# A change to a kernel

A Trainium2 kernel in raw Bass. Each change is traced through the code before it is run; then its result is given, and at the end why.

## The inputs

From the reference program:

~~~python
D_MODEL = 1024
BATCH = 1
SEQ = 512
DEPTH = 2
MEM_LEN = 256
Q_BLOCK = 128
NSA_Q_BLOCK = 32
N_BUCKETS = 32
MAX_DISTANCE = 128
RMS_EPS = 1e-6
ROPE_THETA = 10000.0
NEG_INF = -1e30
D_FF = 2816
A_HEADS = 8
A_KV = 2
A_GRP = A_HEADS // A_KV
A_DH = 64
CMP_LEN = 32
CMP_STRIDE = 16
SLC_LEN = 64
SLC_TOP = 16
WIN = 512
FORCE_BONUS = 1e3
B_HEADS = 8
B_DH = 64
IDX_HEADS = 8
IDX_DH = 32
IDX_TOPK_MAX = 256
C_HEADS = 8
C_Q_RANK = 256
C_KV_RANK = 128
C_DN = 64
C_DR = 32
C_DV = 64
D_HEADS = 4
D_DH = 64
D_DV = 128
X_HEADS = 4
X_DH = 128
N_BIAS_HEADS = A_HEADS + B_HEADS + D_HEADS
EV_SIZES = (A_HEADS * A_DH, 6 * A_KV * A_DH, 3 * A_HEADS,
            B_HEADS * B_DH, B_DH, B_DH, IDX_HEADS * IDX_DH, IDX_DH, IDX_HEADS)
EV_IN = sum(EV_SIZES)
EV_OUT = A_HEADS * A_DH + B_HEADS * B_DH
OD_SIZES = (C_Q_RANK, C_KV_RANK, C_DR, D_HEADS * 2 * D_DH, D_HEADS * 2 * D_DH, D_HEADS * D_DV)
OD_IN = sum(OD_SIZES)
OD_OUT = C_HEADS * C_DV + D_HEADS * D_DV
~~~

The reference program's inputs, by name, type and shape:

~~~text
x: float32 [1, 512, 1024]
mem: float32 [1, 256, 1024]
rel_bias_table: float32 [32, 20]
norm_pre: float32 [2, 4, 1024]
norm_post: float32 [2, 4, 1024]
mem_norm: float32 [2, 1024]
ffn_wg: float32 [2, 2, 1024, 2816]
ffn_wu: float32 [2, 2, 1024, 2816]
ffn_wd: float32 [2, 2, 2816, 1024]
ev_w_in: float32 [1, 1024, 2240]
ev_cmp_pe: float32 [1, 2, 32, 64]
ev_cmp_w: float32 [1, 2, 32, 64, 64]
ev_w_out: float32 [1, 1024, 1024]
od_w_in: float32 [1, 1024, 1952]
od_q_norm: float32 [1, 256]
od_kv_norm: float32 [1, 128]
od_w_uq: float32 [1, 256, 768]
od_w_ukv: float32 [1, 128, 1024]
od_lambda: float32 [1, 4, 64]
od_subln: float32 [1, 128]
od_w_out: float32 [1, 1024, 1024]
xa_wq: float32 [2, 1024, 512]
xa_wkv: float32 [2, 1024, 1024]
xa_wo: float32 [2, 512, 1024]
~~~

## The kernel

This version passes the check below. Parts that the changes do not touch are left out, as marked.

~~~python
import math
import numpy as np
import concourse.bass as bass
from concourse import mybir
F32, F32R, BF16, I32 = mybir.dt.float32, mybir.dt.float32r, mybir.dt.bfloat16, mybir.dt.int32
ACT, ALU = mybir.ActivationFunctionType, mybir.AluOpType
P = 128
D, T, MEM, DFF, DEPTH = 1024, 512, 256, 2816, 2
KC = D // P
NT = T // P
MT = MEM // P
FC = DFF // P
BUCKETS, MAX_DIST = 32, 128
A_HEADS, B_HEADS, C_HEADS, D_HEADS, X_HEADS = 8, 8, 8, 4, 4
BIAS_HEADS = A_HEADS + B_HEADS + D_HEADS
DH, IDX_HEADS, IDX_DH, TOPK = 64, 8, 32, 128
# ... lines 17 to 19 left out
DN, DR, DV = 64, 32, 128
# ... lines 21 to 24 left out
LINE = T + P - 1
# ... lines 26 to 28 left out
R = 4
HALF = (slice(0, T // 2), slice(T // 2, T))
# ... lines 31 to 80 left out
def build(nc, a):
    UNIT, CHUNK, N_UNITS = plan()
# ... lines 83 to 99 left out
    w_hi = [keep.put(f"w_hi{j}", [P, KC * P], F32R) for j in range(R)]
    w_lo = [keep.put(f"w_lo{j}", [P, KC * P], F32R) for j in range(R)]
# ... lines 102 to 108 left out
    step = [keep.put(f"step{j}", [P, T], F32) for j in range(2)]
# ... lines 110 to 115 left out
    rs = keep.put("rsqrt_tmp", [P, 4, 16], F32)
# ... lines 117 to 163 left out
    cq_hi = m.put("cq_hi", [P, 2, T], F32R)
    cq_lo = m.put("cq_lo", [P, 2, T], F32R)
    ckv_hi = m.put("ckv_hi", [P, T], F32R)
    ckv_lo = m.put("ckv_lo", [P, T], F32R)
# ... lines 168 to 174 left out
    diff_o = m.put("diff_o", [P, D_HEADS, T], F32)
    diff_sq = m.put("diff_sq", [P, D_HEADS, T], F32)
    od_y = Region(at).put("od_y", [P, KC, T], F32)
    n = Region(at_od)
    mla_v = n.put("mla_v", [P, NT, T], F32)
    mla_q = n.put("mla_q", [P, C_HEADS, T], F32)
    mla_k = n.put("mla_k", [P, C_HEADS, T], F32)
# ... lines 182 to 200 left out
    line_rows = nc.dram_tensor("bias_line_rows", [BIAS_HEADS, P, LINE + 1], F32, kind="Internal").ap()
    bank = [nc.alloc_psum_tensor(f"bank{b}", [P, 512], F32) for b in range(8)]
    B_STAT, B_RT = 4, 5
    B_T, B_O = (6, 7), (3, 4)
# ... lines 205 to 209 left out
    def bank_of(name, c, half=0):
# ... lines 211 to 215 left out
        return (CHUNK[name] + c) % R
    SQ_SLOTS = [t[:, h] for h in HALF for t in (step[0], step[1], sq[0], sq[1])]
# ... lines 218 to 220 left out
    def post_buf(s, c):
        return (step[0], step[1], sq[0], sq[1])[c - 4] if len(HALVED[s]) > 1 else sq[1]
    B_S = [(0, 1, 2) if n == 3 else (0, 1, 2, 5) for n in range(5)]
    sems = {}
    def sem(name):
        sems.setdefault(name, nc.alloc_semaphore(name))
        return sems[name]
# ... lines 228 to 230 left out
    split_done = sem("split_done")
    unit_done = sem("unit_done")
    chunk_out = sem("chunk_out")
# ... lines 234 to 241 left out
    rsqrt_done = sem("rsqrt_done")
# ... lines 243 to 246 left out
    half_done = sem("half_done")
    half_copied = sem("half_copied")
    last_sq = sem("last_sq")
    hi_done = sem("hi_done")
    lo_done = sem("lo_done")
    dve_done = sem("dve_done")
    turned = sem("turned")
# ... lines 254 to 259 stand in the diff
    q_lo_done = sem("q_lo_done")
    cmp_x_done = sem("cmp_x_done")
    qk_done = sem("qk_done")
    logit_done = sem("logit_done")
    exp_done = sem("exp_done")
    probT_done = sem("probT_done")
    probT_copied = sem("probT_copied")
    pv_done = sem("pv_done")
    coef_done = sem("coef_done")
    scaled = sem("scaled")
    idx_done = sem("idx_done")
    relu_done = sem("relu_done")
    idx_added = sem("idx_added")
    cmp_zero = sem("cmp_zero")
    cmp_done = sem("cmp_done")
    pad_zero = sem("pad_zero")
    gate_exp = sem("gate_exp")
# ... lines 277 to 282 stand in the diff
    diff_out = sem("diff_out")
    sub_sq = sem("sub_sq")
    sub_turned = sem("sub_turned")
    sub_normed = sem("sub_normed")
    sub_hi = sem("sub_hi")
    sub_lo = sem("sub_lo")
    const_in = sem("const_in")
# ... lines 290 to 296 left out
    SQ = {}
    n_sq = n_stat = n_rs = n_rt = n_cp = 0
    for kind, k in [("pre", 0), ("post", 1), ("pre", 1), ("mem", 0), ("post", 2), ("pre", 2), ("post", 3), ("pre", 3),
                    ("post", 4), ("pre", 4), ("post", 5), ("pre", 5), ("cq", 0), ("ckv", 0), ("sub", 0), ("mem", 1),
                    ("post", 6), ("pre", 6), ("post", 7), ("pre", 7), ("post", 8)]:
        SQ[kind, k] = dict(sq=n_sq, stat=n_stat, rs=n_rs, rt=n_rt, cp=n_cp)
        halved = kind in ("pre", "post") and k in HALVED
        pieces = (1 + (kind == "post")) if halved else 1
        n_sq += {"cq": 2, "ckv": 1, "sub": 0}.get(kind, 8)
# ... lines 306 to 308 left out
        n_rt += pieces * (kind != "sub")
# ... lines 310 to 321 left out
    SPLIT, n_split = {}, 0
    for name, k in [("pre0", 8), ("pre1", 16), ("ev_o", 8), ("mem0", 8), ("pre2", 8), ("xo0", 4), ("pre3", 16),
                    ("pre4", 16), ("pre5", 16), ("cq", 2), ("ckv", 1), ("od_o", C_HEADS), ("mem1", 8), ("pre6", 8),
                    ("xo1", 4), ("pre7", 16)]:
        SPLIT[name] = n_split
# ... lines 327 to 336 left out
    def kind_of(job):
        phase, (kind, h, i) = job
        w = P * (i + 1)
        q = slice(P * i, P * i + P)
        off = T - P - P * i
        s = dict(blocks=i + 1, rows=P, w=w, mask=None, k_lo=None, scale=-DH ** -0.5)
        s.update(opens=True, closes=True, turns=True)
        if kind == "cmp":
            n = 8 * i + 7
            bias = lambda k: ev_strip[k % 4][:, off + CMP_LEN - 1:off + CMP_LEN + CMP_STRIDE * (n - 1):CMP_STRIDE]
            s.update(w=2 * GC, blocks=1, rows=2 * GC, q=ev[:, QA + h, q], k=kc[:], v=[vc[0:2 * GC, :]],
                     out=(h, slice(0, P), q), closes=False, strip=2 * h + 1,
                     parts=[(GC * g, n, bias(2 * h + g), gates[:, i, 3 * (h + 4 * g):3 * (h + 4 * g) + 1]) for g in range(2)])
            return s
        if kind in ("slc", "win"):
# ... lines 352 to 354 left out
            s.update(q=q_st[k % 4][:, q], k=k_st[n][0][:, 0:w], k_lo=k_st[n][1][:, 0:w], strip=k,
                     v=[v_pad[b][g][:, j, :] for j in range(i + 1)],
                     out=(h % 4, slice(0, P), q), opens=False, closes=n == 3,
                     parts=[(0, w, ev_strip[k % 4][:, off:off + w], gates[:, i, 3 * h + b + 1:3 * h + b + 2])])
        elif kind == "dsa":
            g = A_HEADS + h
            s.update(q=q_st[g % 4][:, q], k=k_st[4][0][:, 0:w], k_lo=k_st[4][1][:, 0:w], strip=g,
                     v=[v_pad[2][h % 2][:, j, :] for j in range(i + 1)],
                     parts=[(0, w, ev_strip[g % 4][:, off:off + w], None)], opens=h % 2 == 0, closes=h % 2 == 1,
                     out=(4 + h // 2, slice(0, P), q), mask=taken_mask[:, i - 1, 0:w] if i else None)
# ... lines 365 to 405 left out
    def up_ready(engine, unit, k):
        if k < 3:
            engine.wait_ge(mla_chunk, 3 * unit + k + 1)
        else:
            engine.wait_ge(unit_done, UNIT["uq"] + unit + 1)
# ... lines 411 to 417 left out
    with nc.Block() as block:
        @block.sync
        def _(sp):
# ... lines 421 to 423 left out
            def load(j, src, cols):
                sp.dma_start(raw[j][:, 0:cols], src).then_inc(raw_loaded[j], 16)
            def load_x(c):
                sp.dma_start(x[:, c, :], a["x"][:, c, :]).then_inc(x_in[c], 16)
            def stream(u0, n, source, first=0, cols=KC * P):
                for k in range(first, n):
                    if (n - k) % R == 0:
                        break
                    if u0 + k >= R:
                        sp.wait_ge(split_done, u0 + k - R + 1)
# ... lines 434 to 437 left out
                with sp.Fori(0, loops) as i:
                    for b in range(R):
                        sp.wait_ge(split_done, R * i + u0 + k + b - R + 1)
                        load((u0 + k + b) % R, source(R * i + k + b), cols)
            def ffn(f):
# ... lines 443 to 451 left out
                with sp.Fori(0, KC // R) as i:
                    for b in range(3 * R):
                        n, part = b // 3, b % 3
                        at, t = P * sum(DOWN_TILES[:part]), P * DOWN_TILES[part]
                        sp.wait_ge(split_done, 3 * R * i + u0 + b - R + 1)
# ... lines 457 to 479 left out
        def _(pool):
# ... lines 481 to 483 left out
            def split(j, cols, u, loaded, free):
                pool.wait_ge(raw_loaded[j], loaded)
                if free is not None:
                    pool.wait_ge(unit_done, free)
                pool.sem_inc(slot_taken, 1)
                pool.tensor_scalar(w_hi[j][:, 0:cols], raw[j][:, 0:cols], 1.0, 0.0, ALU.mult, ALU.add).then_inc(hi_split, 1)
                pool.wait_ge(hi_split, u + 1)
                pool.tensor_tensor(w_lo[j][:, 0:cols], raw[j][:, 0:cols], w_hi[j][:, 0:cols].bitcast(F32),
                                   ALU.subtract).then_inc(split_done, 1)
# ... lines 493 to 536 left out
            def q_parts(k0, k1):
# ... lines 538 to 540 left out
                for k in range(k0, k1):
                    src, hi, lo = q_head(k)
# ... lines 543 to 593 left out
            for n in range(2):
                if n == 1:
# ... lines 596 to 600 left out
                    pool.wait_ge(split_done, UNIT["ukv"] + 1)
                    pool.wait_ge(chunk_out, CHUNK["uq"] + 2)
# ... lines 603 to 613 left out
        def _(pe):
            def product(b, j, tile, hi, lo, first, last, n=T, at=0):
                w, out = slice(P * tile, P * tile + P), bank[b][:, at:at + n]
                pe.matmul(out, w_hi[j][:, w], hi, start=first, stop=False)
                pe.matmul(out, w_hi[j][:, w], lo, start=False, stop=False)
                return pe.matmul(out, w_lo[j][:, w], hi, start=False, stop=last)
            def chunk_of_unit(u, c, j, b, hi, lo, n=T):
                pe.wait_ge(split_done, u + 1)
# ... lines 622 to 624 left out
                mm.then_inc(unit_done, 1)
# ... lines 626 to 642 left out
            def turn_r(key, tiles):
                pe.wait_ge(rsqrt_done, SQ[key]["rs"] + 1)
# ... lines 645 to 647 left out
            def half_sums(s, half):
                key, first = ("post", s), HALVED[s][0]
                pe.wait_ge(sq_added, ADD[key] + first - 1)
                pe.wait_ge(sq_done, SQ[key]["sq"] + first + (half + 1) * len(HALVED[s]) - half)
# ... lines 652 to 661 left out
            def turn_half(s, half):
                pe.wait_ge(rsqrt_done, SQ["post", s]["rs"] + half + 1)
# ... lines 664 to 667 left out
            def post_norm(s, fill=None):
# ... lines 669 to 673 left out
                pe.wait_ge(sq_done, SQ[key]["sq"] + KC)
# ... lines 675 to 678 left out
            def spare_unit(name):
                u, c0 = UNIT[name] + R, CHUNK[name]
                pe.wait_ge(split_done, u + 1)
# ... lines 682 to 684 left out
                mm.then_inc(unit_done, 1)
            def pre_norm(s, name):
                key, u0, c0 = ("pre", s), UNIT[name], CHUNK[name]
                for t in range(2 * KC + LAG[-1]):
                    for k in range(R):
# ... lines 690 to 693 left out
                        if k == 0:
                            pe.wait_ge(hi_done, SPLIT[f"pre{s}"] + i + 1)
                            pe.wait_ge(lo_done, SPLIT[f"pre{s}"] + i + 1)
                        if i == 0:
                            pe.wait_ge(split_done, u0 + k + 1)
# ... lines 699 to 701 left out
                        if i == 2 * KC - 1:
                            mm.then_inc(unit_done, 1)
# ... lines 704 to 707 left out
                    if t == 2 * KC:
                        pe.wait_ge(pre_added, PRE_ADD[s + 1])
                        sums(sq_sum, NT, True, False)
                        pe.wait_ge(sq_done, SQ[key]["sq"] + 2 * KC)
# ... lines 712 to 718 left out
            def pre_norm_by_halves(s, name):
                key, u0, c0 = ("pre", s), UNIT[name], CHUNK[name]
                for half in range(2):
                    for k in range(R):
                        if half == 0:
                            pe.wait_ge(split_done, u0 + k + 1)
                            pe.wait_ge(chunk_out, c0 + k - R + 1)
                        for c in range(4 * half, 4 * half + 4):
                            pe.wait_ge(lo_done, SPLIT[f"pre{s}"] + c + 1)
                            mm = product((c0 + k) % R, (u0 + k) % R, c, h_hi[:, c, :], h_lo[:, c, :], c == 0, c == KC - 1)
                        if half:
                            mm.then_inc(unit_done, 1)
# ... lines 731 to 735 left out
            def first_pre_norm():
                pe.wait_ge(split_done, 1)
                for c in range(KC):
                    pe.wait_ge(lo_done, c + 1)
                    mm = product(0, 0, c, h_hi[:, c, :], h_lo[:, c, :], c == 0, c == KC - 1)
                mm.then_inc(unit_done, 1)
                for k in range(1, R):
# ... lines 743 to 745 left out
                    pe.wait_ge(split_done, k + 1)
                    for c in range(KC):
                        mm = product(k, k, c, h_hi[:, c, :], h_lo[:, c, :], c == 0, c == KC - 1)
                    mm.then_inc(unit_done, 1)
# ... lines 750 to 754 left out
            def ffn(s, f):
# ... lines 756 to 761 left out
                u0, c0 = UNIT[name], CHUNK[name]
                for n in range(KC - 1):
                    for part, tiles in enumerate(DOWN_TILES):
                        u, k0 = u0 + 3 * n + part, sum(DOWN_TILES[:part])
                        pe.wait_ge(split_done, u + 1)
# ... lines 767 to 770 left out
                        for k in range(k0, k0 + tiles):
                            mm = product(bank_of(name, n), u % R, k - k0, act_hi[:, k, :], act_lo[:, k, :],
                                         k == 0, k == FC - 1)
                        mm.then_inc(unit_done, 1)
                for half, t in enumerate(HALF):
                    pe.wait_ge(chunk_out, c0 + (KC - 1 if half else KC - R))
                    for part, tiles in enumerate(DOWN_TILES):
                        u, k0 = u0 + 3 * (KC - 1) + part, sum(DOWN_TILES[:part])
                        pe.wait_ge(split_done, u + 1)
                        for k in range(k0, k0 + tiles):
                            mm = product(bank_of(name, KC - 1, half), u % R, k - k0, act_hi[:, k, t], act_lo[:, k, t], k == 0, k == FC - 1,
# ... lines 782 to 784 left out
                            if half == 1 and k == k0 + tiles - 1:
                                mm.then_inc(unit_done, 1)
# ... lines 787 to 793 left out
            def turn_rows(key, k, src, tiles):
                n = TURN[key] + k
                for i in range(tiles):
                    mm = pe.transpose(bank[B_T[n % 2]][:, P * i:P * i + P], src[:, P * i:P * i + P], ident[:])
                mm.then_inc(turned, 1)
            def attention(phase, hooks={}):
# ... lines 800 to 802 left out
                def logit(s):
                    j, info = j0 + s, infos[s]
                    banks = B_S[phase]
                    if s >= len(banks):
                        pe.wait_ge(logit_done, j - len(banks) + 1)
                    if info["mask"] is not None and JOBS[phase][s][1] == 0:
                        pe.wait_ge(mask_done, JOBS[phase][s][2])
# ... lines 810 to 815 stand in the diff
                        pe.wait_ge(k_lo_pool, 2 * s)
                    if phase == 0 and JOBS[0][s] == ("dsa", 0, 0):
                        pe.wait_ge(k_lo_pool, 9)
                    more = info["mask"] is not None
                    if info["k_lo"] is not None:
                        pe.matmul(out, info["q"], info["k"], start=True, stop=False)
                        mm = pe.matmul(out, info["q"], info["k_lo"], start=False, stop=not more)
# ... lines 823 to 839 left out
                def output(s):
# ... lines 841 to 846 left out
                    if chunk >= 2 and info["opens"] and tokens.start == 0 and features.start == 0:
                        if phase == 2:
                            pe.wait_ge(sub_sq, chunk - 1)
                        else:
                            pe.wait_ge(lo_done, SPLIT[OUT_KEY[phase]] + chunk - 1)
# ... lines 852 to 866 left out
            def out_projection(name, s, mem):
                u0, c0 = UNIT[name], CHUNK[name]
# ... lines 869 to 876 left out
                def fill(share):
                    if share == 0:
                        pe.wait_ge(lo_done, SPLIT[f"mem{mem}"] + KC)
                    for k in MEM_SHARES[share]:
                        u, c = UNIT[f"xkv{mem}"] + k, CHUNK[f"xkv{mem}"] + k
# ... lines 882 to 884 left out
            def even_mixer(s):
                pre_norm(s, "ev_in")
                c0 = CHUNK["ev_in"]
                def half_chunk(c, part):
                    u, b = UNIT["ev_in"] + c, c0 + c
                    if part == 0:
                        pe.wait_ge(split_done, u + 1)
                        pe.wait_ge(chunk_out, b - R + 1)
                    for k in range(4 * part, 4 * part + 4):
                        mm = product(b % R, u % R, k, h_hi[:, k, :], h_lo[:, k, :], k == 0, k == KC - 1)
                    if part:
                        mm.then_inc(unit_done, 1)
# ... lines 897 to 915 left out
                for k, src in enumerate((VS, VW)):
                    pe.wait_ge(chunk_out, c0 + src + 1)
                    turn_rows("ev_v", k, ev[:, src, :], NT)
# ... lines 919 to 934 left out
                pe.wait_ge(lo_done, SPLIT["ev_o"] + KC)
                out_projection("ev_out", s, 0)
            def cross(s, n):
                pre_norm_by_halves(s, f"xq{n}")
                for h in range(X_HEADS):
                    if h >= 2:
                        pe.wait_ge(rows_done, V_ROWS[f"xv{n}"] + h - 1)
                    pe.wait_ge(chunk_out, CHUNK[f"xkv{n}"] + X_HEADS + h + 1)
                    turn_rows(f"xv{n}", h, xkv[:, X_HEADS + h, :], MT)
                pe.wait_ge(rows_done, V_ROWS[f"xv{n}"] + X_HEADS)
                pe.wait_ge(chunk_out, CHUNK[f"xq{n}"] + X_HEADS)
                attention(1 if n == 0 else 4)
                u0, c0 = UNIT[f"xo{n}"], CHUNK[f"xo{n}"]
                pe.wait_ge(lo_done, SPLIT[f"xo{n}"] + X_HEADS)
                for c in range(R):
                    pe.wait_ge(split_done, u0 + c // 2 + 1)
                    pe.wait_ge(chunk_out, c0 + c - R + 1)
                    for k in range(X_HEADS):
                        mm = product((c0 + c) % R, (u0 + c // 2) % R, X_HEADS * (c % 2) + k, h_hi[:, k, :],
                                     h_lo[:, k, :], k == 0, k == X_HEADS - 1)
                    if c % 2:
                        mm.then_inc(unit_done, 1)
                for half, t in enumerate(HALF):
                    for c in range(R, KC):
                        pe.wait_ge(split_done, u0 + c // 2 + 1)
# ... lines 960 to 962 left out
                        for k in range(X_HEADS):
                            mm = product(bank_of(f"xo{n}", c), (u0 + c // 2) % R, X_HEADS * (c % 2) + k, h_hi[:, k, t],
                                         h_lo[:, k, t], k == 0, k == X_HEADS - 1, T // 2, T // 2 * half)
                        mm.then_inc(half_done if half == 0 or c % 2 == 0 else unit_done, 1)
# ... lines 967 to 970 left out
            def odd_mixer(s):
                pre_norm(s, "od_in")
                c0 = CHUNK["od_in"]
                chunks("od_in", 8, R + 1, h_hi, h_lo)
                pe.wait_ge(sq_done, SQ["cq", 0]["sq"] + 2)
# ... lines 976 to 979 left out
                pe.wait_ge(sq_done, SQ["ckv", 0]["sq"] + 1)
                sums(sq[0], NT, True, True).then_inc(stat_done, 1)
                chunks("od_in", OD_IN, 12, h_hi, h_lo)
                pe.wait_ge(mla_ready, 2)
                turn_r(("ckv", 0), NT)
                for h in range(D_HEADS):
                    if h >= 2:
                        pe.wait_ge(rows_done, V_ROWS["dv"] + h - 1)
                    pe.wait_ge(chunk_out, c0 + DVT + h + 1)
# ... lines 989 to 994 stand in the diff
                        n = NT * h + i
# ... lines 996 to 1030 stand in the diff
                    if h:
                        pe.wait_ge(sub_normed, h)
                    for i in range(NT):
                        r = rs[:, 3, NT * h + i:NT * h + i + 1].to_broadcast([P, P])
                        mm = pe.transpose(bank[B_RT][:, P * i:P * i + P], r, ident[:])
                    mm.then_inc(sub_turned, 1)
                attention(3, {SUB_AT * (h + 1): lambda h=h: turn_sub(h) for h in range(D_HEADS)})
                pe.wait_ge(lo_done, SPLIT["od_o"] + C_HEADS)
                pe.wait_ge(sub_lo, D_HEADS)
# ... lines 1040 to 1054 left out
        def _(act):
            def pre_norm_parts(s):
# ... lines 1057 to 1061 left out
                for c in range(KC):
# ... lines 1063 to 1067 left out
                    act.activation(h_hi[:, c, :], x[:, c, :], ACT.Copy, scale=gains[:, g:g + 1]).then_inc(hi_done, 1)
# ... lines 1069 to 1072 left out
            def pre_norm_halves(s, name, y):
                def square(i):
                    half, c = divmod(i, KC)
                    if i == 5:
                        act.wait_ge(stat_done, SQ["post", s]["stat"] + 2)
# ... lines 1078 to 1080 left out
                for i in range(2 * KC):
# ... lines 1082 to 1086 left out
                    act.activation(hi_copy, x[:, c, t], ACT.Copy, scale=gains[:, g:g + 1]).then_inc(hi_copied, 1)
                    act.activation(h_hi[:, c, t], x[:, c, t], ACT.Copy, scale=gains[:, g:g + 1]).then_inc(hi_done, 1)
                    square(i)
                pre_norm_r(s)
            def first_half(s, name, y, c):
                src = bank[bank_of(name, c)][:, HALF[0]]
                act.wait_ge(half_done, HALF0[s] + c - HALVED[s][0] + 1)
                act.activation(post_buf(s, c)[:, HALF[0]], src, ACT.Square).then_inc(sq_done, 1)
                act.activation(y[:, c, HALF[0]], src, ACT.Copy).then_inc(half_copied, 1)
            def last_half(s, name, y, c):
                src = bank[bank_of(name, c, 1)][:, HALF[1]]
                if c % 2:
                    act.wait_ge(unit_done, UNIT[name] + (3 * KC if len(HALVED[s]) == 1 else c // 2 + 1))
                else:
                    act.wait_ge(half_done, HALF0[s] + 4 + (c - 4) // 2 + 1)
                act.activation(post_buf(s, c)[:, HALF[1]], src, ACT.Square).then_inc(last_sq if c == KC - 1 else sq_done, 1)
                act.activation(y[:, c, HALF[1]], src, ACT.Copy).then_inc(chunk_out, 1)
            def pre_norm_r(s):
                act.wait_ge(r_turned, SQ["pre", s]["rt"] + 1)
                act.activation(r_sb[:], bank[B_RT][:], ACT.Copy).then_inc(r_copied, 1)
# ... lines 1107 to 1109 left out
            def squares(s, name, y, n0=0, n1=KC):
                key = ("post", s)
                last_unit = UNIT[name] + LAST_UNITS[name.rstrip("0123")]
                for c in range(n0, n1):
                    src = y[:, c, :]
                    if c == KC - 1:
                        act.wait_ge(unit_done, last_unit)
                        src = bank[(CHUNK[name] + c) % R][:]
                    else:
                        act.wait_ge(chunk_out, CHUNK[name] + c + 1)
                    if c >= 3:
                        act.wait_ge(sq_added, ADD[key] + c - 2)
                    act.activation((sq_sum if c == 0 else sq[c % 2])[:], src, ACT.Square).then_inc(sq_done, 1)
# ... lines 1123 to 1142 left out
            def copy_rows(key, k, dst, tiles):
                n = TURN[key] + k
                act.wait_ge(turned, n + 1)
                src = bank[B_T[n % 2]][:, 0:P * tiles].rearrange("p (i t) -> p i t", i=tiles)
                act.activation(dst, src, ACT.Copy).then_inc(rows_done, 1)
            def copy_half(key, k, dst, frm, to):
                n = TURN[key] + k
                act.wait_ge(turned, n + 1)
                src = bank[B_T[n % 2]][:].rearrange("p (i t) -> p i t", i=NT)[:, :, frm:frm + DH]
                return act.activation(dst[:, :, to:to + DH], src, ACT.Copy)
            def load_strip(phase, k):
                heads, bufs, strip_in, _ = STRIPS[phase]
                src = bass.AP(line_rows.tensor, P * (LINE + 1) * heads[k] + P - 1, [[LINE, P], [1, T]])
                act.dma_start(bufs[k % len(bufs)][:], src).then_inc(strip_in[k % len(bufs)], 16)
# ... lines 1157 to 1159 left out
            def attention(phase, hooks={}):
# ... lines 1161 to 1179 left out
                def copy(s):
# ... lines 1181 to 1188 left out
                    act.activation(probTs[t % N_PROBT][0:info["rows"], 0:w], bank[B_T[t % 2]][0:info["rows"], 0:w],
                                   ACT.Copy).then_inc(probT_copied, 1)
                def output_leaves(s):
                    f = infos[s]["out"][0]
                    act.wait_ge(pv_done, infos[s]["turn"] + 1)
                    src = bank[B_O[f % 2]]
                    if phase == 2:
                        act.activation(diff_o[:, f, :], src[:], ACT.Copy).then_inc(diff_out, 1)
                        act.activation(diff_sq[:, f, :], src[:], ACT.Square).then_inc(sub_sq, 1)
                    else:
                        rows, chunk = out_rows(phase, f)
                        act.activation(h_hi[rows, chunk, :], src[rows, :], ACT.Copy).then_inc(hi_done, 1)
# ... lines 1201 to 1209 left out
            def memory(n, split_key):
                act.wait_ge(lo_done, SPLIT[split_key] + KC)
                act.dma_start(mem_sb[:], a["mem"]).then_inc(aux_in, 16)
                act.wait_ge(aux_in, AUX[f"mem{n}"])
                for c in range(KC):
                    g = G_MEM + KC * n + c
                    act.activation(mem_hi[:, c, :], mem_sb[:, c, :], ACT.Copy, scale=gains[:, g:g + 1]).then_inc(hi_done, 1)
# ... lines 1217 to 1220 left out
            def memory_r(n):
                act.wait_ge(r_turned, SQ["mem", n]["rt"] + 1)
                act.activation(r_mem[:], bank[B_RT][:, 0:MEM], ACT.Copy).then_inc(r_copied, 1)
            def even_mixer(s):
# ... lines 1225 to 1241 left out
                c0 = CHUNK["ev_in"]
                def k_high(n):
                    for half in range(2):
                        act.activation(k_st[n][0][DH * half:DH * half + DH, :], k_rows(n), ACT.Copy).then_inc(k_hi_done, 1)
# ... lines 1246 to 1253 left out
                act.activation(k_st[4][0][:], ev[:, KB, :], ACT.Copy).then_inc(k_hi_done, 1)
# ... lines 1255 to 1260 left out
                for g in range(2):
                    act.activation(kc[DH * g:DH * g + DH, GC * g:GC * g + N_CMP], bank[4][0:DH, N_CMP * g:N_CMP * g + N_CMP],
                                   ACT.Copy).then_inc(rows_done, 1)
                act.wait_ge(cmp_done, 2)
                act.activation(vcT[:], bank[5][0:DH, 0:2 * N_CMP], ACT.Copy).then_inc(rows_done, 1)
                act.wait_ge(cmp_done, 3)
                for g in range(2):
                    cols = slice(DH * g, DH * g + DH)
                    act.activation(vc[GC * g:GC * g + N_CMP, cols], bank[4][0:N_CMP, P + DH * g:P + DH * g + DH],
                                   ACT.Copy).then_inc(rows_done, 1)
# ... lines 1271 to 1281 left out
            def odd_mixer(s):
                pre_norm_halves(s, "down2", y_ffn)
                first_strips(2)
                c0 = CHUNK["od_in"]
# ... lines 1286 to 1288 left out
                act.wait_ge(stat_done, SQ["cq", 0]["stat"] + 1)
                act.activation(sq[0][:], od[:, CKV, :], ACT.Square).then_inc(sq_done, 1)
                for k in range(2):
                    act.wait_ge(mla_ready, k + 1)
                    act.activation(cq_hi[:, k, :], od[:, CQ + k, :], ACT.Copy).then_inc(hi_done, 1)
                for h in range(D_HEADS):
                    copy_rows("dv", h, dv[:, h, :, :], NT)
                act.wait_ge(mla_ready, 3)
                act.activation(ckv_hi[:], od[:, CKV, :], ACT.Copy).then_inc(hi_done, 1)
                attention(2)
                act.wait_ge(logit_done, JOB0[3])
# ... lines 1300 to 1313 stand in the diff
                def sub_high(h):
                    act.wait_ge(sub_normed, h + 1)
                    act.activation(h_hi[:, 4 + h, :], diff_o[:, h, :], ACT.Copy).then_inc(sub_hi, 1)
                attention(3, hooks={SUB_AT * (h + 1) + 2: lambda h=h: sub_high(h) for h in range(D_HEADS)})
                act.wait_ge(sub_lo, D_HEADS)
                memory(1, "od_o")
                squares(s + 1, "od_out", od_y, 0, 5)
# ... lines 1321 to 1329 left out
            act.activation(lines[:, 0:512], bank[6][0:BIAS_HEADS, :], ACT.Copy).then_inc(rows_done, 1)
            act.activation(lines[:, 512:LINE + 1], bank[7][0:BIAS_HEADS, 0:LINE + 1 - 512], ACT.Copy).then_inc(rows_done, 1)
# ... lines 1332 to 1336 left out
            act.activation(ident_bf[:], ident[:], ACT.Copy).then_inc(lam_exp, 1)
# ... lines 1338 to 1349 left out
        def _(dve):
# ... lines 1351 to 1356 left out
            def rsqrt_op(k, d, at=0, w=NT):
                y0, y1, t_sb, y = (rs[:, j, at:at + w] for j in range(4))
# ... lines 1359 to 1380 left out
                else:
                    dve.scalar_tensor_tensor(y, part, 5.0, y1, ALU.add, ALU.mult).then_inc(rsqrt_done, 1)
# ... lines 1383 to 1386 left out
            def rsqrt(key, w, d):
                dve.wait_ge(stat_done, SQ[key]["stat"] + 1)
                for k in range(10):
                    rsqrt_op(k, d, 0, w)
            def pre_norm(s, c):
                g = G_PRE + KC * s + c
                dve.wait_ge(hi_done, SPLIT[f"pre{s}"] + c + 1)
                dve.scalar_tensor_tensor(h_lo[:, c, :], x[:, c, :], gains[:, g:g + 1], h_hi[:, c, :].bitcast(F32),
                                         ALU.mult, ALU.subtract).then_inc(lo_done, 1)
            def pre_norm_r(s):
                rsqrt(("pre", s), NT, D)
                dve.wait_ge(r_copied, SQ["pre", s]["cp"] + 1)
            def seam(s, y, mem=None):
                rsqrt(("post", s), NT, D)
                dve.wait_ge(r_turned, SQ["post", s]["rt"] + 1)
# ... lines 1402 to 1421 left out
            def seam_halves(s, name, y):
                key, w = ("post", s), NT // 2
                dve.wait_ge(stat_done, SQ[key]["stat"] + 1)
                for k in range(10):
                    rsqrt_op(k, D, 0, w)
                dve.wait_ge(r_turned, SQ[key]["rt"] + 1)
                B_FROM = 3
                def other_rsqrt(k):
                    if 0 <= k < 10:
                        if k == 0:
                            dve.wait_ge(stat_done, SQ[key]["stat"] + 2)
                        rsqrt_op(k, D, w, w)
                def scaled(i):
                    half, c = divmod(i, KC)
                    t, g = HALF[half], G_POST + KC * (s - 1) + c
                    if i == KC:
                        dve.wait_ge(r_turned, SQ[key]["rt"] + 2)
                    if c in HALVED[s] and half == 0:
                        dve.wait_ge(half_copied, COPIED0[s] + c - HALVED[s][0] + 1)
                    if c in HALVED[s] and half == 1:
                        dve.wait_ge(chunk_out, CHUNK[name] + c + 1)
# ... lines 1443 to 1450 left out
                def low(i):
# ... lines 1452 to 1454 left out
                    dve.scalar_tensor_tensor(h_lo[:, c, t], x[:, c, t], gains[:, g:g + 1], hi_copy.bitcast(F32),
                                             ALU.mult, ALU.subtract).then_inc(lo_done, 1)
# ... lines 1457 to 1468 left out
            def leave(name, c, unit, dst, r):
                dve.wait_ge(unit_done, UNIT[name] + unit)
                b = bank_of(name, c)
                dve.tensor_tensor(dst, bank[b][:, 0:r.shape[-1]], r, ALU.mult).then_inc(chunk_out, 1)
            def add_square(s, c):
                key = ("post", s)
                dve.wait_ge(sq_done, SQ[key]["sq"] + c + 1)
# ... lines 1476 to 1478 left out
            def halved_chunks(s, name, y, unit_of):
                first = HALVED[s][0]
                for c in range(first):
                    if c >= 2:
                        add_square(s, c - 1)
                    dve.wait_ge(unit_done, UNIT[name] + unit_of(c))
                    dve.tensor_copy(y[:, c, :], bank[bank_of(name, c)][:]).then_inc(chunk_out, 1)
                add_square(s, first - 1)
            def output_chunks(s, name, y, unit_of, c0=0, c1=KC):
                key = ("post", s)
                for c in range(c0, c1):
                    if c >= 2:
                        add_square(s, c - 1)
                    dve.wait_ge(unit_done, UNIT[name] + unit_of(c))
                    if c == KC - 1:
                        dve.wait_ge(sq_done, SQ[key]["sq"] + KC)
                    dve.tensor_copy(y[:, c, :], bank[(CHUNK[name] + c) % R][:]).then_inc(chunk_out, 1)
            def ffn(s, f):
                u0, c0 = UNIT[f"up{f}"], CHUNK[f"up{f}"]
                def pair(i, first, p, gate_bank):
                    k, n = 4 * first + 2 * p, 2 * first + p
                    dve.wait_ge(unit_done, 4 * i + u0 + k + 1)
                    dve.tensor_tensor(gate[p][:], bank[gate_bank][:], r_sb[:], ALU.mult).then_inc(chunk_out, 1)
                    dve.wait_ge(unit_done, 4 * i + u0 + k + 2)
# ... lines 1503 to 1519 left out
            def memory(n):
                key = ("mem", n)
                for c in range(KC):
                    g = G_MEM + KC * n + c
                    dve.wait_ge(hi_done, SPLIT[f"mem{n}"] + c + 1)
                    dve.scalar_tensor_tensor(mem_lo[:, c, :], mem_sb[:, c, :], gains[:, g:g + 1],
                                             mem_hi[:, c, :].bitcast(F32), ALU.mult, ALU.subtract).then_inc(lo_done, 1)
                    if c:
                        dve.wait_ge(sq_done, SQ[key]["sq"] + c + 1)
# ... lines 1529 to 1531 left out
            def attention(phase, hooks={}):
# ... lines 1533 to 1573 left out
                def low(s):
                    f = infos[s]["out"][0]
                    rows, chunk = out_rows(phase, f)
                    dve.wait_ge(hi_done, SPLIT[OUT_KEY[phase]] + f + 1)
                    dve.tensor_tensor(h_lo[rows, chunk, :], bank[B_O[f % 2]][rows, :], h_hi[rows, chunk, :].bitcast(F32),
                                      ALU.subtract).then_inc(lo_done, 1)
# ... lines 1580 to 1589 left out
            def even_mixer(s):
# ... lines 1591 to 1643 left out
                dve.wait_ge(chunk_out, CHUNK["ev_in"] + EV_IN)
# ... lines 1645 to 1647 left out
                rsqrt(("mem", 0), MT, D)
                output_chunks(s + 1, "ev_out", ev_y, lambda c: c + 1, R, KC)
                dve.wait_ge(r_copied, SQ["mem", 0]["cp"] + 1)
# ... lines 1651 to 1657 left out
            def odd_mixer(s):
# ... lines 1659 to 1662 left out
                dve.wait_ge(chunk_out, CHUNK["od_in"] + 8)
                for key, d, cs, g0, lo in ((("cq", 0), 2 * P, (CQ, CQ + 1), G_Q, (cq_lo[:, 0, :], cq_lo[:, 1, :])),
                                           (("ckv", 0), P, (CKV,), G_KV, (ckv_lo[:],))):
                    rsqrt(key, NT, d)
                    leave_to(*((8, 12) if key[0] == "cq" else (12, OD_IN)))
                    dve.wait_ge(r_turned, SQ[key]["rt"] + 1)
                    for k, c in enumerate(cs):
                        dve.scalar_tensor_tensor(od[:, c, :], od[:, c, :], gains[:, g0 + k:g0 + k + 1], bank[B_RT][:],
                                                 ALU.mult, ALU.mult).then_inc(mla_ready, 1)
                    for k, c in enumerate(cs):
                        hi = cq_hi[:, k, :] if key[0] == "cq" else ckv_hi[:]
# ... lines 1674 to 1680 stand in the diff
                small(dve.tensor_tensor(step[0][e, :], od[DR:2 * DR, KR, :], rope_t[DR:2 * DR, 1, :], ALU.mult))
                dve.tensor_tensor(step[1][e, :], step[1][e, :], step[0][e, :], ALU.add).then_inc(krope_done, 1)
                for k in range(4):
# ... lines 1684 to 1695 stand in the diff
                def norm_sub(h):
                    dve.wait_ge(sub_turned, h + 1)
                    dve.wait_ge(diff_out, h + 1)
                    dve.scalar_tensor_tensor(diff_o[:, h, :], diff_o[:, h, :], lam[:, 5:6], bank[B_RT][:],
                                             ALU.mult, ALU.mult).then_inc(sub_normed, 1)
                def sub_low(h):
                    dve.wait_ge(sub_hi, h + 1)
                    dve.tensor_tensor(h_lo[:, 4 + h, :], diff_o[:, h, :], h_hi[:, 4 + h, :].bitcast(F32),
                                      ALU.subtract).then_inc(sub_lo, 1)
                hooks = {SUB_AT * (h + 1) + 1: lambda h=h: norm_sub(h) for h in range(D_HEADS)}
                hooks.update({SUB_AT * (h + 1) + 3: lambda h=h: sub_low(h) for h in range(D_HEADS)})
# ... lines 1707 to 1709 left out
                rsqrt(("mem", 1), MT, D)
                output_chunks(s + 1, "od_out", od_y, lambda c: c + 1, R, KC)
                dve.wait_ge(r_copied, SQ["mem", 1]["cp"] + 1)
# ... lines 1713 to 1744 left out
def constants():
# ... lines 1746 to 1749 left out
    half = DR // 2
# ... lines 1751 to 1768 left out
def kernel(x, mem, rel_bias_table, norm_pre, norm_post, mem_norm, ffn_wg, ffn_wu, ffn_wd,
# ... lines 1770 to 1799 left out
    cq, ckv, kr, rest = w[:, :256], w[:, 256:384], w[:, 384:416], w[:, 416:]
# ... lines 1801 to 1823 left out
~~~

## The check

Each version is built for the chip and then run in the instruction-level simulator with its race detector on. The run must end, and the outputs must be finite and agree with the reference within bounds. A version can fail by a data race, a semaphore race, a deadlock, NaN or inf, wrong values, a read of memory that it has not written, or a refusal by the build. The simulator fills memory that was never written with NaN and refuses most reads of bytes that still belong to an earlier tile.

## Change 1, to the kernel above

~~~diff
--- before.py
+++ after.py
@@ -254,6 +254,7 @@
     rows_done = sem("rows_done")
     mask_done = sem("mask_done")
     krope_done = sem("krope_done")
+    krope_in = sem("krope_in")
     k_hi_done = sem("k_hi_done")
     k_lo_pool = sem("k_lo_pool")
     q_hi_done = sem("q_hi_done")
@@ -277,6 +278,7 @@
     lam_exp = sem("lam_exp")
     q_nope = sem("q_nope")
     mla_chunk = sem("mla_chunk")
+    v_made = sem("v_made")
     pool_rope = sem("pool_rope")
     rope_added = sem("rope_added")
     mla_ready = sem("mla_ready")
@@ -810,6 +812,9 @@
                     if phase == 2 and s == 3:
                         pe.wait_ge(lo_done, SPLIT["ckv"] + 1)
                     out = bank[banks[s % len(banks)]][:, 0:info["w"]]
+                    if phase == 3 and s < 3:
+                        pe.wait_ge(q_nope, 4 + 4 + s + 2)
+                        pe.wait_ge(chunk_out, CHUNK["uq"] + 8 + s + 2)
                     if phase == 0 and JOBS[0][s][2] == 0 and JOBS[0][s][0] in ("slc", "dsa"):
                         pe.wait_ge(q_lo_done, info["strip"] + 1)
                     if phase == 0 and s in (1, 2, 3, 4):
@@ -989,6 +994,25 @@
                     turn_rows("dv", h, od[:, DVT + h, :], NT)
                 pe.wait_ge(rows_done, V_ROWS["dv"] + D_HEADS)
                 attention(2)
+                uq, ukv, c0 = UNIT["uq"], UNIT["ukv"], CHUNK["uq"]
+                jv = ukv % R
+                def up_queries(unit):
+                    pe.wait_ge(split_done, uq + unit + 1)
+                    for m_ in range(4):
+                        for k in range(2):
+                            mm = product((c0 + m_) % R, (uq + unit) % R, 2 * m_ + k, cq_hi[:, k, :], cq_lo[:, k, :],
+                                         k == 0, k == 1)
+                        mm.then_inc(*((mla_chunk, 1) if m_ < 3 else (unit_done, 1)))
+                def value_rows(i):
+                    tok = slice(P * i, P * i + P)
+                    out = bank[4 + i][:]
+                    pe.matmul(out, ckv_hi[:, tok], w_hi[jv][:, T:2 * T], start=True, stop=False)
+                    pe.matmul(out, ckv_hi[:, tok], w_lo[jv][:, T:2 * T], start=False, stop=False)
+                    mm = pe.matmul(out, ckv_lo[:, tok], w_hi[jv][:, T:2 * T], start=False, stop=True)
+                    mm.then_inc(v_made, 1)
+                pe.wait_ge(lo_done, SPLIT["ckv"] + 1)
+                pe.wait_ge(sub_sq, D_HEADS - 1)
+                up_queries(0)
                 pe.wait_ge(sub_sq, D_HEADS)
                 for h in range(D_HEADS):
                     for i in range(NT):
@@ -996,35 +1020,18 @@
                         mm = pe.matmul(bank[B_STAT][:, n:n + 1], diff_sq[:, h, P * i:P * i + P], ones[:],
                                        start=n == 0, stop=n == NT * D_HEADS - 1, skip_group_check=True)
                 mm.then_inc(stat_done, 1)
-                uq, ukv, c0 = UNIT["uq"], UNIT["ukv"], CHUNK["uq"]
-                jv = ukv % R
-                pe.wait_ge(lo_done, SPLIT["ckv"] + 1)
-                def up_queries(unit):
-                    pe.wait_ge(split_done, uq + unit + 1)
-                    for m_ in range(4):
-                        for k in range(2):
-                            mm = product((c0 + m_) % R, (uq + unit) % R, 2 * m_ + k, cq_hi[:, k, :], cq_lo[:, k, :],
-                                         k == 0, k == 1)
-                        mm.then_inc(*((mla_chunk, 1) if m_ < 3 else (unit_done, 1)))
-                up_queries(0)
                 pe.wait_ge(split_done, ukv + 1)
-                pe.wait_ge(rsqrt_done, SQ["sub", 0]["rs"] + 1)
-                for i in range(NT):
-                    tok = slice(P * i, P * i + P)
-                    out = bank[4 + i][:]
-                    pe.matmul(out, ckv_hi[:, tok], w_hi[jv][:, T:2 * T], start=True, stop=False)
-                    pe.matmul(out, ckv_hi[:, tok], w_lo[jv][:, T:2 * T], start=False, stop=False)
-                    pe.matmul(out, ckv_lo[:, tok], w_hi[jv][:, T:2 * T], start=False, stop=True)
+                for i in range(1, NT):
+                    value_rows(i)
                 pe.wait_ge(chunk_out, c0 + 4)
                 up_queries(1)
-                pe.wait_ge(q_nope, 4)
-                pe.wait_ge(chunk_out, c0 + 8)
+                pe.wait_ge(rsqrt_done, SQ["sub", 0]["rs"] + 1)
+                value_rows(0)
                 for m_ in range(4):
+                    pe.wait_ge(q_nope, 3 + m_ + 1)
                     mm = product((c0 + m_) % R, jv, m_, ckv_hi[:], ckv_lo[:], True, True)
                     mm.then_inc(*((mla_chunk, 1) if m_ < 3 else (unit_done, 1)))
-                pe.wait_ge(chunk_out, c0 + 12)
-                pe.wait_ge(q_nope, 4 + 4 + NT)
-                pe.wait_ge(mla_ready, 4)
+                pe.wait_ge(krope_in, 16)
                 pe.wait_ge(pool_rope, 4)
                 pe.wait_ge(rope_added, 4)
                 def turn_sub(h):
@@ -1300,14 +1307,19 @@
                 act.dma_start(rope_t[:], a["consts"][:, C_ROPE:C_END].rearrange("p (k t) -> p k t", k=2)).then_inc(aux_in, 16)
                 act.dma_start(od_causal[:], a["consts"][:, C_CAUSAL:C_CAUSAL + T]).then_inc(aux_in, 16)
                 b0 = CHUNK["uq"]
+                act.wait_ge(krope_done, 1)
+                act.dma_start(mla_k[DN:DN + DR, :, :],
+                              step[1][DN:DN + DR, :].unsqueeze(1).to_broadcast([DR, C_HEADS, T])).then_inc(krope_in, 16)
+                for i in range(1, NT):
+                    act.wait_ge(v_made, i)
+                    act.activation(mla_v[:, i, :], bank[4 + i][:], ACT.Copy).then_inc(q_nope, 1)
                 for k in range(4):
                     up_ready(act, 1, k)
                     src = bank[(b0 + k) % R]
+                    act.activation(mla_q[0:DN, 2 * k + 1, :], src[DN:P, :], ACT.Copy).then_inc(chunk_out, 1)
                     act.activation(mla_q[0:DN, 2 * k, :], src[0:DN, :], ACT.Copy).then_inc(q_nope, 1)
-                    act.activation(mla_q[0:DN, 2 * k + 1, :], src[DN:P, :], ACT.Copy).then_inc(chunk_out, 1)
-                act.wait_ge(krope_done, 1)
-                for i in range(NT):
-                    act.activation(mla_v[:, i, :], bank[4 + i][:], ACT.Copy).then_inc(q_nope, 1)
+                act.wait_ge(v_made, NT)
+                act.activation(mla_v[:, 0, :], bank[4][:], ACT.Copy).then_inc(q_nope, 1)
                 for k in range(4):
                     up_ready(act, 2, k)
                     act.activation(mla_k[0:DN, 2 * k, :], bank[(b0 + k) % R][0:DN, :], ACT.Copy).then_inc(q_nope, 1)
@@ -1674,7 +1686,6 @@
                         dve.wait_ge(hi_done, SPLIT[key[0]] + k + 1)
                         dve.tensor_tensor(lo[k], od[:, c, :], hi.bitcast(F32), ALU.subtract).then_inc(lo_done, 1)
                 attention(2)
-                rsqrt(("sub", 0), NT * D_HEADS, DV)
                 dve.wait_ge(aux_in, AUX["od"])
                 e = slice(DN, DN + DR)
                 small(dve.tensor_tensor(step[1][e, :], od[0:DR, KR, :], rope_t[0:DR, 0, :], ALU.mult))
@@ -1684,12 +1695,11 @@
                     up_ready(dve, 0, k)
                     dve.tensor_tensor(rope_x[k][:], bank[(CHUNK["uq"] + k) % R][:], rope_t[:, k % 2, :],
                                       ALU.mult).then_inc(chunk_out, 1)
+                rsqrt(("sub", 0), NT * D_HEADS, DV)
                 dve.wait_ge(chunk_out, CHUNK["uq"] + 4)
                 for k in range(4):
                     rows = slice(DR * k, DR * k + DR)
                     dve.tensor_tensor(mla_q[e, 4 + k, :], rope_x[2][rows, :], rope_x[3][rows, :], ALU.add).then_inc(rope_added, 1)
-                dve.wait_ge(krope_done, 1)
-                dve.tensor_copy(mla_k[e, :, :], step[1][e, :].unsqueeze(1).to_broadcast([DR, C_HEADS, T])).then_inc(mla_ready, 1)
                 for k in range(4):
                     up_ready(dve, 2, k)
                     dve.tensor_copy(mla_k[0:DN, 2 * k + 1, :], bank[(CHUNK["uq"] + k) % R][DN:P, :]).then_inc(chunk_out, 1)
~~~

### Trace

1. The diff, in order.
 - New semaphores `krope_in` and `v_made`.
 - `logit(s)`: in phase 3, s < 3 gains waits on `q_nope` and `chunk_out`.
 - PE: `up_queries(0)` moves ahead of the statistics matmuls, after `sub_sq` 3.
 - PE: `value_rows(1..3)` (banks 5, 6, 7) run before unit 1, `value_rows(0)` (bank 4) after it. Unit 2 waits on `q_nope` 4+m_. The waits for `chunk_out` c0+8 and c0+12, `q_nope` 12 and `mla_ready` 4 go, and `krope_in` 16 comes.
 - ACT: `krope_done`, then a DMA into `mla_k[64:96]`, V rows 1 to 3, unit 1 with the odd head first, V row 0, unit 2.
 - DVE: `rsqrt("sub")` moves after the rope products. The rope copy into `mla_k` and its `mla_ready` increment go.

2. Can `up_queries(0)` overwrite a live bank after only `sub_sq` 3? Its products use banks 0 to 3. `output_leaves` reads `B_O[f % 2]`: f=0 bank 3, f=1 bank 4, f=2 bank 3, f=3 bank 4. `sub_sq` 3 is attached to the Square of f=2, the later ACT read of bank 3. Head 3 is in bank 4, which unit 0 does not touch. Logit banks 0 to 2 feed probabilities that every PV needs, and PE has already issued the last PV. The statistics still follow `sub_sq` 4 before writing bank 4.

3. Banks 5, 6 and 7 lose the wait on `rsqrt_done`. The rsqrt input is `B_STAT`=4, not these. Bank 5 held phase 2 logits, banks 6 and 7 the probability transposes. Both are consumed before the last PV. `value_rows(0)` writes bank 4 and comes after `rsqrt_done`, so the statistics have been read.

4. `v_made` and `q_nope` by count. `v_made`: rows 1, 2, 3 give 1, 2, 3 and row 0 gives 4. ACT waits 1, 2, 3, then NT=4. `q_nope`: V rows give 1, 2, 3; unit 1 gives 4, 5, 6, 7; V row 0 gives 8; unit 2 gives 9 to 12. PE for unit 2 waits 4, 5, 6, 7, which are exactly unit 1 copies k=0 to 3. The odd-head copy is the earlier instruction on the same strict FIFO engine (the Trainium skill, PSUM page), so the even-head increment comes last. The code's own `diff_out`, then `sub_sq`, release uses the same shape.

5. Does dropping `chunk_out` c0+8 mix increments? DVE unit 2 k=0 can post while ACT unit 1 k=1 has not posted. A count of c0+10 could thus be rope 4 + ACT 3 + DVE 3. The first waits in this range are those of `logit`. At s=0 PE first waits `q_nope` 4+4+0+2=10, which requires all four ACT `chunk_out` increments. Then c0+10 can only mean DVE has made two. s=1 needs 11 and 11, s=2 needs 12 and 12. Earlier waits, c0+4 by PE and DVE and c0+2 by Pool, cannot be met by ACT, since unit 1 starts only after c0+4.

6. Do those waits free the logit banks? Phase 3 uses banks 0, 1, 2. After s=0, unit 2 chunks k=0 and 1 have been read; after s=1, k=2; after s=2, k=3. With c0 mod 4 = 3, k=1 is bank 0, k=2 bank 1, k=3 bank 2, k=0 bank 3: each fits exactly. With c0 mod 4 = 0 it also fits; with 1 or 2, s=0 would overwrite an unread bank. The `plan()` body is left out. A count from the shapes: the odd input has 2+1+1+4+4+4=16 chunks. The even input plausibly has 4+6+4+1+2 plus two packed ones, 19. The other projections are multiples of 4 (44+8, 8, 4). That gives 3, though not proved by printed lines.

7. Data for those logits: s=0 has heads 0 to 3 of `mla_k` in rows 0:64, s=1 heads 0 to 5, s=2 all. In head order, the first jobs need no more. Rope rows come from `krope_in`, `pool_rope` and `rope_added`. `q_nope` 10 also covers all V rows, so banks 4 to 7 are read before phase 3 transposes and outputs use them.

8. The new DMA: source `step[1][64:96]` with a zero-step head dim, destination `mla_k[64:96, 8, 512]`. Both sides are fp32 SBUF, partitions are in dim 0, there is no cast, and it is issued from ACT. A source may repeat (the Trainium skill, DMA page). It needs the full 16, which PE waits for. `krope_done` orders the source write. A later user of `step[1]` in phase 3 would follow logits, hence follow `krope_in`.

9. `mla_v`, `mla_q` and `mla_k` start at `at_od`, over the odd buffers, 8+16+16=40 KiB per partition. Can the DMA land on data still read? ACT issues it after its `attention(2)`, whose last `output_leaves` waits on the last `pv_done`, so PE reads of odd operands and `dv` are over. If `od` (32 KiB) and `dv` (8 KiB) are the first two buffers, the 40 KiB ends before `diff_o`. `diff_o` must survive into phase 3 in the passing code too. `diff_sq` is read later now relative to this DMA; its placement depends on left-out lines.

10. `mla_v` writes over `od` KR: ACT now waits `krope_done` first, and the rope reads of `od[..., KR, :]` precede that. The early DVE writes to `step` and `rope_x` no longer follow `stat_done`. `rope_x` follows `mla_chunk` 1, so PE has finished attention 2, though not the `diff_sq` matmuls. The allocation of `rope_x` is left out; nothing printed makes it an alias of `diff_sq`. The Pool rope still waits for c0+2, after DVE's krope work.

11. Deadlock check: DVE krope needs only `aux_in`; ACT then issues its DMA and waits `v_made`. PE needs `chunk_out` c0+4 from DVE, whose rope products need only unit 0. DVE rsqrt needs `stat_done`, posted before `value_rows(1)`. PE's `rsqrt_done` wait comes after unit 1 is issued. No cycle. The removed fourth `mla_ready` increment has no remaining printed waiter; the others stop at 3.

12. The counts close everywhere. The riskiest new access is the phase 3 logit into banks 0 to 2 while unit 2 is still being evacuated, closed by `pe.wait_ge(q_nope, 4 + 4 + s + 2)` with the following `chunk_out` wait. What remains is hidden layout (`CHUNK["uq"]` mod 4, `rope_x`, `diff_sq`). The forecast is a pass.

Verdict before the run: it passes the check (chance of passing: 73 in 100).

### Result

The version passed the check. It also gave the right result on a Trainium2 chip.

## Why change 1 passed

A near version failed with a semaphore race:

~~~text
SemaphoreRace: DVE (I-17630) increments semaphore 108:chunk_out from 227 to 228 and is not ordered after PE (I-9965)'s wait for it >= 225, which can be met by Activation (I-14097) (incremented it to 225) and also by this update: on hardware the wait may pass after either.
~~~

From that version to this one:

~~~diff
--- before.py
+++ after.py
@@ -1030,5 +1030,4 @@
                 for m_ in range(4):
                     pe.wait_ge(q_nope, 3 + m_ + 1)
-                    pe.wait_ge(chunk_out, c0 + 4 + m_ + 1)
                     mm = product((c0 + m_) % R, jv, m_, ckv_hi[:], ckv_lo[:], True, True)
                     mm.then_inc(*((mla_chunk, 1) if m_ < 3 else (unit_done, 1)))
@@ -1318,6 +1317,6 @@
                     up_ready(act, 1, k)
                     src = bank[(b0 + k) % R]
+                    act.activation(mla_q[0:DN, 2 * k + 1, :], src[DN:P, :], ACT.Copy).then_inc(chunk_out, 1)
                     act.activation(mla_q[0:DN, 2 * k, :], src[0:DN, :], ACT.Copy).then_inc(q_nope, 1)
-                    act.activation(mla_q[0:DN, 2 * k + 1, :], src[DN:P, :], ACT.Copy).then_inc(chunk_out, 1)
                 act.wait_ge(v_made, NT)
                 act.activation(mla_v[:, 0, :], bank[4][:], ACT.Copy).then_inc(q_nope, 1)
~~~

The easiest thing to break is the hand-over of banks 0 to 3 from unit 1 to unit 2. `chunk_out` counts both ACT's unit 1 copies and DVE's unit 2 copies.

The near version waited for `chunk_out` at `c0 + 4 + m_ + 1` inside the unit 2 loop. Its message names a PE wait for 225, met by Activation, and an unordered DVE update from 227 to 228. Those values fit c0 = 219 and m_ = 1 (likely). DVE's first unit 2 copy needs only the m_ = 0 product, which PE issues before the m_ = 1 wait, so its increment could also meet that wait. The checker's rule, from the message, is that a wait must not be meetable by an update that it did not count and that is ordered neither after it nor after the updates that it counted.

This version waits only for `pe.wait_ge(q_nope, 3 + m_ + 1)`. ACT alone makes the printed increments: three V rows, then one per unit 1 chunk. The odd-head copy, which carries `chunk_out`, now precedes the even-head copy that carries `q_nope`. By the Trainium skill's PSUM page, ScalarE's queue is strict FIFO, so that count covers both reads of the bank.

Later, `pe.wait_ge(q_nope, 4 + 4 + s + 2)` asks for at least 10, hence all of ACT's unit 1 increments. The following waits, c0+10 to c0+12, then need two to four DVE copies.

The trace in hindsight. The forecast was right. Steps 4 and 5 decided it: they found that ACT and DVE increments of `chunk_out` can mix, and that `q_nope` separates them. Step 6 rested on a guess at `CHUNK["uq"]` mod 4; the message's numbers fit 219, which is 3 mod 4, as guessed. Steps 9 and 10 rested on left-out lines that place `diff_sq`, `od` and `rope_x`. The simulator pass shows that no overlap there tripped its checks, and the chip run gave the right result. Step 12 ranked the phase 3 logit banks as riskiest, while the near version failed one stage earlier, in the unit 2 loop that step 4 had closed.

To carry over. When a wait between stages is dropped and two engines increment one semaphore, check whether the later stage's increments can meet a wait meant for the earlier stage while ordered neither after that wait nor after the increments that it counts; also check that a replacement semaphore is raised by one engine, or by increments ordered one after another, on the last read of the bank.
